# A change to a kernel

A Trainium2 kernel in raw Bass. Each change is traced through the code before it is run; then its result is given, and at the end why.

## The inputs

From the reference program:

~~~python
D_MODEL = 1024
BATCH = 1
SEQ = 512
DEPTH = 1
MEM_LEN = 256
HG_HEADS = 4
HG_KEY_DIM = 128
HG_VAL_DIM = 128
HG_KW = HG_HEADS * HG_KEY_DIM
HG_VW = HG_HEADS * HG_VAL_DIM
HG_CHUNK = 64
ATT_Q_HEADS = 8
ATT_KV_HEADS = 2
ATT_GROUP = ATT_Q_HEADS // ATT_KV_HEADS
ATT_HEAD_DIM = 64
ATT_QW = ATT_Q_HEADS * ATT_HEAD_DIM
ATT_KVW = ATT_KV_HEADS * ATT_HEAD_DIM
WINDOW = 128
ATT_BLOCK = 128
ROPE_THETA = 500000.0
ROT_DIM = ATT_HEAD_DIM // 4
MEM_HEADS = 4
MEM_HEAD_DIM = D_MODEL // MEM_HEADS
D_FF = 2816
CONV_WIDTH = 3
NORM_EPS = 1e-6
IN_SPLITS = (HG_KW, HG_KW, HG_KW, HG_VW, HG_VW, ATT_QW, ATT_KVW, ATT_KVW, D_MODEL, D_MODEL)
IN_COLS = sum(IN_SPLITS)
SPLIT_IDX = [int(c) for c in np.cumsum(IN_SPLITS)[:-1]]
DEPTH_2 = 2
N_EVEN = (DEPTH_2 + 1) // 2
N_ODD = DEPTH_2 // 2
POOL_WINDOWS = (2, 4, 8, 16)
POOL_GROUPS = len(POOL_WINDOWS)
POOL_DIM = D_MODEL // 2
POOL_GROUP_DIM = POOL_DIM // POOL_GROUPS
MLA_HEADS = 8
QK_NOPE_DIM = D_MODEL // 16
Q_BLOCK = 128
def setup_inputs(seed=0):
    out = dict(first_inputs(seed))
    for name, value in second_inputs(seed + 1).items():
        if name != "x":
            out[name + "_2"] = value
    return out
def setup_inputs(seed=0):
    import zlib
    import numpy as np
    out = dict(_drawn_inputs(seed))
    spreads = {}
    factors = {'norm_mix': 3.517,
     'hg_norm': 5.359,
     'attn_sink': 64.0,
     'norm_mem': 8.0,
     'norm_mem_kv': 8.0,
     'norm_ffn': 2.682,
     'conv_b': 7.71,
     'a_q_a_norm_2': 8.0,
     'a_kv_a_norm_2': 5.766,
     'a_q_head_norm_2': 8.0,
     'a_k_head_norm_2': 8.0,
     'ffn2_norm_2': 7.688,
     'a_pool_scale_2': 7.448}
    for name, (base, spread) in spreads.items():
        noise = np.random.default_rng([zlib.crc32(name.encode()), seed]).standard_normal(out[name].shape)
        drawn = base * np.exp(spread * noise) if base else spread * noise
        out[name] = __import__('jax').numpy.asarray(drawn.astype(out[name].dtype))
    for name, factor in factors.items():
        out[name] = (out[name] * factor).astype(out[name].dtype)
    return out
~~~

## The kernel

This version passes the check below. Parts that the changes do not touch are left out, as marked.

~~~python
from contextlib import ExitStack
import numpy as np
import concourse.bass as bass
from concourse import mybir
F32 = mybir.dt.float32
F32R = mybir.dt.float32r
U8 = mybir.dt.uint8
I32 = mybir.dt.int32
ALU = mybir.AluOpType
ACT = mybir.ActivationFunctionType
AX = mybir.AxisListType
P = 128
S = 512
# ... lines 14 to 21 left out
WIN_HEADS, WIN_KV, WIN_D = 8, 2, 64
WIN_TILES = WIN_HEADS // 2
MEM_HEADS, MEM_D = 4, 256
MLA_HEADS, MLA_NOPE, MLA_ROPE, MLA_V = 8, 64, 32, 64
# ... lines 26 to 31 left out
PHASES = [
    ("qf", 6, 12), ("v", 2, 4), ("gq", 4, 8), ("kv_a", 1, 2), ("merge", 12, 32), ("mix_out", 4, 8),
# ... lines 34 to 42 left out
C0, T0 = {}, {}
_c = _t = 0
for _name, _n, _m in PHASES:
    C0[_name], T0[_name] = _c, _t
# ... lines 47 to 53 left out
for _name, _n in [("norm_mix", 8), ("norm_mem", 8), ("norm_mem_kv", 8), ("norm_ffn", 8), ("final_norm", 8),
                  ("ffn1_0", 8), ("ffn1_1", 8), ("mix_0", 8), ("mix_1", 8), ("ffn2_0", 8), ("ffn2_1", 8),
                  ("hg_norm", 4), ("conv_b", 22), ("conv_w0", 22), ("conv_w1", 22), ("conv_w2", 22),
                  ("q_a_norm", 3), ("kv_a_norm", 2), ("q_head", 1), ("k_head", 1), ("pool_scale", 4),
# ... lines 58 to 75 left out
def past(n):
    return n + 1
def free(ap, offset, dims):
    return bass.AP(tensor=ap.tensor, offset=ap.offset + offset, ap=[ap.ap[0]] + dims)
def build(nc, stream, x_in, mem_in, pos_in, par_in, const_in, out):
    ctx = ExitStack()
    with ctx:
# ... lines 83 to 90 left out
        H_AT, XH_AT, XL_AT = take(KT * TILE), take(KT * TILE), take(KT * TILE)
# ... lines 92 to 123 left out
        att_hi = place("att_hi", hid(34), [P, WIN_TILES, S], F32R)
        att_lo = place("att_lo", hid(38), [P, WIN_TILES, S], F32R)
# ... lines 126 to 133 left out
        qa = place("qa", hid(0), [P, WIN_TILES, S])
# ... lines 135 to 187 left out
        k_h = place("k_h", XL_AT, [P, MLA_HEADS, S])
# ... lines 189 to 228 left out
        va_hi_ready, k_hi_ready, k_ready, wa_qhi, wT_hi_ready = (
            sem("va_hi_ready"), sem("k_hi_ready"), sem("k_ready"), sem("wa_qhi"), sem("wT_hi_ready"))
        wa_q, wa_scores, wa_s, wa_max, wa_exp, wa_den, wa_p, wa_turned, wa_pT, wa_o, wa_hi, att_ready = (
            sem("wa_q"), sem("wa_scores"), sem("wa_s"), sem("wa_max"), sem("wa_exp"), sem("wa_den"), sem("wa_p"),
# ... lines 233 to 283 left out
        def walk(engine, n, body, first=0):
            with engine.Fori(first, n) as it:
# ... lines 286 to 309 left out
        def _(act):
# ... lines 311 to 392 left out
            def ls_tail(it):
                for level in range(1, 8):
                    w = 1 << (level - 1)
                    for e in range(2):
# ... lines 397 to 399 left out
                        else:
                            act.wait_ge(ls_o, past(it * 2))
# ... lines 402 to 405 left out
                    if level == 2:
                        split_hi((C0["gq"] + 2, it * 2))
                        act.wait_ge(acc_evac, it * 4 + (T0["gq"] + 2))
                        act.activation(rows(g_silu, it * 2, 2), rows(g_silu, it * 2, 2), ACT.Silu).then_inc(g_ready, 1)
                for e in range(2):
                    a = A[e][:, :, :]
                    act.wait_ge(ls_scores, it * 2 * LEVELS + 2 * 8 + e + 1)
                    act.activation(free(a, P, [[1280, 2], [384, 2], [1, P]]),
                                   ps[:, 4 + 2 * e, :].rearrange("p (a b n) -> p a b n", a=2, b=2), ACT.Copy).then_inc(ls_cross, 1)
                for e in range(2):
                    act.wait_ge(ls_scores, it * 2 * LEVELS + 2 * 9 + e + 1)
                    act.activation(A[e][:, 0:2, 256:512], ps[:, 5 + 2 * e, :].rearrange("p (a n) -> p a n", a=2),
                                   ACT.Copy).then_inc(ls_cross, 1)
                    act.activation(A[e][:, 2:4, 0:256], ps[:, e, :].rearrange("p (a n) -> p a n", a=2),
                                   ACT.Copy).then_inc(ls_cross, 1)
                for e in range(2):
                    act.wait_ge(ls_o, past(it * 2 + e + 1))
                    act.activation(KK[e][:, 0, :], ps[:, 5 + 2 * e, :], ACT.Square).then_inc(ls_sq, 1)
                for e in range(2):
                    act.wait_ge(ls_ss, it * 2 + e + 1)
                    act.activation(KK[e][:, 1, :], ps[:, 4 + 2 * e, :], ACT.Sqrt, bias=pc("eps", 0), scale=1.0 / HK).then_inc(ls_std, 1)
                split_hi((C0["gq"] + 3, it * 2))
                for e in range(2):
                    act.wait_ge(ls_norm, it * 8 + 4 * e + 4)
                    act.activation(row(rec_hi, it * 2 + e), TA[e][:, :, :].rearrange("p a n -> p (a n)"), ACT.Copy).then_inc(ls_hi, 1)
            walk(act, 2, ls_tail)
            act.wait_ge(rec_ready, past(HEADS))
            act.dma_start(band[:, :, :], cc("band", 4 * 384).rearrange("p (a n) -> p a n", a=4)).then_inc(const_landed, 16)
            act.dma_start(perm1[:, :], cc("perm1", P)).then_inc(const_landed, 16)
            act.wait_ge(chunk_done, C0["kv_a"] + 1)
            act.activation(va_hi[:, :, :], ps[:, (T0["kv_a"] + 1) % 4, :].rearrange("p (a n) -> p a n", a=BLK), ACT.Copy).then_inc(va_hi_ready, 1)
            split_hi((C0["kv_a"] + 2, 0))
            def q_round(j):
                act.activation(q_hi[:, :], row(qa, j), ACT.Copy).then_inc(wa_qhi, 1)
            def exponentials(j, p):
                act.wait_ge(wa_max, j * 4 + (2 * p + 2))
                for n in range(BLK):
                    act.activation(w_s[p][:, n, :], w_s[p][:, n, :], ACT.Exp, bias=small[:, 4 * p + n:4 * p + n + 1],
                                   accum_out=small[:, 8 + 4 * p + n:9 + 4 * p + n])
                act.activation(small[:, 16 + 4 * p:20 + 4 * p], small[:, 4 * p:4 * p + 4], ACT.Exp,
                               bias=pc("sink", j + 4 * p)).then_inc(wa_exp, 1)
            def divided(j, p):
                act.wait_ge(wa_den, j * 4 + (2 * p + 2))
                act.wait_ge(wa_exp, j * 2 + (p + 1))
                for n in range(BLK):
                    ins = act.activation(w_s[p][:, n, :], w_s[p][:, n, :], ACT.Copy, scale=small[:, 24 + 4 * p + n:25 + 4 * p + n])
                ins.then_inc(wa_p, 1)
            def wa_tile(j, last=False):
                if not last:
                    act.wait_ge(wa_scores, j * 2 + 2)
                    q_round(j + 1)
                for p in range(2):
                    half = slice(64 * p, 64 * p + 64)
                    act.wait_ge(wa_turned, j * 2 + (p + 1))
                    act.activation(wT_hi[:, 0:2, 0:384], ps[:, 4:6, 0:384], ACT.Copy)
                    act.activation(wT_hi[:, 2, :], ps[:, 6, :], ACT.Copy).then_inc(wT_hi_ready, 1)
                    if not (last and p == 1):
                        exponentials(j + p, 1 - p)
                        divided(j + p, 1 - p)
                    act.wait_ge(wa_o, j * 2 + (p + 1))
                    act.activation(row(att_hi, j)[half], ps[half, 7, :], ACT.Copy).then_inc(wa_hi, 1)
            act.wait_ge(rot_step, 3)
            act.activation(k_hi[:, :], k_pad[:, :], ACT.Copy).then_inc(k_hi_ready, 1)
            act.wait_ge(rot_step, 3 * 2)
            q_round(0)
            exponentials(0, 0)
            divided(0, 0)
            act.wait_ge(rot_step, 3 * 5)
            walk(act, WIN_TILES - 1, wa_tile)
            wa_tile(WIN_TILES - 1, last=True)
            act.wait_ge(att_ready, past(2 * WIN_TILES))
            act.dma_start(mem_raw[:, :, :], mem_in).then_inc(mem_landed, 16)
            c0, t0 = C0["merge"], T0["merge"]
            def merge(it):
                for j in range(2):
                    t = it * 16 + (t0 + 8 * j)
                    n = it * 4 + 2 * j
                    split_hi((c0 + 2 + 3 * j, it * 6))
                    for e in range(2):
                        act.wait_ge(acc_evac, t + e + 1)
                        act.activation(gate_b[:, e, 0:S], gate_b[:, e, 0:S], ACT.Sigmoid).then_inc(gate_sig, 1)
                    split_hi((c0 + 3 + 3 * j, it * 6))
                    for e in range(2):
                        act.wait_ge(acc_evac, t + e + 3)
                        act.activation(up_b[:, e, :], up_b[:, e, :], ACT.Sigmoid).then_inc(gate_sig, 1)
                    split_hi((c0 + 4 + 3 * j, it * 6))
                    for e in range(2):
                        act.wait_ge(mrg_sum, n + e + 1)
                        act.activation(row(mrg_hi, n + e), up_b[:, e, :], ACT.Copy).then_inc(mrg_hi_ready, 1)
            walk(act, 2, merge)
            act.wait_ge(mem_stat, 1)
            act.activation(mem_r, ps[:, 5, 0:MEM], ACT.Sqrt, bias=pc("eps", 0), scale=1.0 / D).then_inc(mem_std, 1)
            for k in range(KT):
                act.wait_ge(mem_n, k + 1)
                act.activation(mem_hi[:, k, :], mem_t[:, k % 2, :], ACT.Copy).then_inc(mem_hi_ready, 1)
            residual("mix_out")
            def mem_chunks(name, to):
                c0, t0, n0 = C0[name], T0[name], 0 if name == "mem_k" else 4
                def step(it):
# ... lines 505 to 568 left out
                split_hi((c0 + j + 2, 0))
            for i in range(5):
                act.wait_ge(acc_evac, T0["a_in"] + i + 1)
                act.activation(lat_q2[:, i, :], lat[:, i, :], ACT.Square).then_inc(lat_sq, 1)
            split_hi((c0 + 5, 0))
            for i in range(2):
                act.wait_ge(lat_stat, i + 1)
                act.activation(lat_r[:, i, :], ps[:, 5 + i, :], ACT.Sqrt, bias=pc("eps", 0),
                               scale=1.0 / (Q_LORA if i == 0 else KV_LORA)).then_inc(lat_std, 1)
            for i in range(5):
                act.wait_ge(lat_n, i + 1)
                act.activation(lat_hi[:, i, :], lat[:, i, :], ACT.Copy).then_inc(lat_hi_ready, 1)
            split_hi((c0 + 6, 0))
            act.wait_ge(chunk_done, C0["mla"])
            act.wait_ge(acc_evac, T0["a_in"] + 6)
            act.activation(k_h[MLA_NOPE:MLA_QK, :, :], free(lat[MLA_NOPE:MLA_QK, 5, :], 0, [[0, MLA_HEADS], [1, S]]),
                           ACT.Copy).then_inc(kr_copied, 1)
            split_hi((c0 + 7, 0))
            def head_rows(w):
                act.wait_ge(hd_rstd, w + 1)
                if w:
                    act.wait_ge(sp_ready, 8)
                act.activation(hd_rhi[0:8, :], hd_r[w][0:8, :], ACT.Copy).then_inc(hd_rhi_ready, 1)
                act.wait_ge(hd_rsplit, w + 1)
                def heads(it):
                    for e in range(2):
                        own = ident[0:8, bass.ds(it * 2 + e, 1)]
                        act.wait_ge(la_spread, past(it * 2 + 8 * w))
                        act.activation(sp_hi[e][0:8, :], hd_rhi[0:8, :].bitcast(F32), ACT.Copy, scale=own)
                        act.activation(sp_lo[e][0:8, :], hd_rlo[0:8, :].bitcast(F32), ACT.Copy, scale=own).then_inc(sp_ready, 1)
                walk(act, MLA_HEADS // 2, heads)
            for w, src in enumerate((q_h, k_h)):
                for i in range(MLA_HEADS):
                    act.wait_ge(acc_evac, T0["mla"] + (i + 1 if w == 0 else 12 + i // 2 + 1))
                    if w == 1:
                        act.wait_ge(kr_copied, 1)
                    if 8 * w + i >= 2:
                        act.wait_ge(hd_stat, 8 * w + i - 1)
                    act.activation(hd_q[i % 2][0:MLA_QK, :], src[0:MLA_QK, i, :], ACT.Square).then_inc(hd_sq, 1)
                act.wait_ge(hd_stat, 8 * w + 8)
                act.activation(hd_r[w][0:8, :], ps[0:8, 4 + w, :], ACT.Sqrt, bias=par[0:8, COL["eps"]:COL["eps"] + 1],
                               scale=1.0 / MLA_QK).then_inc(hd_std, 1)
                if w == 0:
                    for g in range(4):
                        act.wait_ge(pool_step, 8 + g + 1)
                        act.activation(pl_hi[:, g, :], u_p[:, g, PAD:PAD + S], ACT.Copy).then_inc(pl_hi_ready, 1)
# ... lines 615 to 623 stand in the diff
            def exponentials(v, e):
                act.wait_ge(la_max, 2 * v + 2)
                for n in range(BLK):
                    b, c = CAUSAL_AT[n + 1]
                    w = (n + 1) * P
                    ins = act.activation(l_p[e][:, b, c:c + w], ps[:, 3 * e + b, c:c + w], ACT.Exp, bias=small[:, 4 * e + n:4 * e + n + 1],
                                         scale=MLA_QK ** -0.5, accum_out=small[:, 8 + 4 * e + n:9 + 4 * e + n])
                ins.then_inc(la_exp, 1)
            def divided(v, e):
                act.wait_ge(la_den, v + 1)
                act.wait_ge(la_exp, v + 1)
                for n in range(BLK):
                    b, c = CAUSAL_AT[n + 1]
                    w = (n + 1) * P
                    ins = act.activation(l_p[e][:, b, c:c + w], l_p[e][:, b, c:c + w], ACT.Copy, scale=small[:, 24 + 4 * e + n:25 + 4 * e + n])
                ins.then_inc(la_p, 1)
            def out_hi(it, e):
                act.wait_ge(la_o, it * 2 + (e + 1))
# ... lines 642 to 651 stand in the diff
            exponentials(1, 1)
            divided(0, 0)
            mla_heads(0, first=True)
            walk(act, MLA_HEADS // 2 - 1, mla_heads, 1)
            mla_heads(MLA_HEADS // 2 - 1, last=True)
            out_hi(MLA_HEADS // 2 - 1, 1)
            residual("a_out")
            stat(NS0["a_out"])
            up("up2")
            residual("down2")
            stat(NS0["down2"])
            up("up3")
            residual("down3")
            stat(NS0["down3"])
            c0 = C0["c_in"]
            def conv_mix(it):
                for j in range(2):
                    for k in range(3):
                        split_hi((c0 + 2 + 3 * j + k, it * 6))
                    for e in range(2):
                        act.wait_ge(cz_ready, it * 4 + 2 * j + e + 1)
                        act.activation(row(cc_hi, it * 4 + 2 * j + e), cv[:, e, :], ACT.Copy).then_inc(cc_hi_ready, 1)
            walk(act, 2, conv_mix)
            residual("c_out")
            stat(NS0["c_out"])
            up("up4")
            residual("down4")
        @block.vector
        def _(dve):
            for at_start in (rec_ready, wa_s, wa_pT, att_ready, mo_ready, la_sin, cat1_ready, mrg_ready, f_ready):
                dve.sem_inc(at_start, 1)
            def split_lo(c):
                n, reg = c
                if isinstance(reg, int) and n + reg >= CHUNKS:
                    return
                slot = n % 2
                dve.wait_ge(hi_ready, reg + (n + 1))
                dve.tensor_tensor(w_lo[slot][:, :], stage[slot][:, :], w_hi[slot][:, :].bitcast(F32),
                                  ALU.subtract).then_inc(lo_ready, 1)
            def norm_rstd(n):
                dve.wait_ge(std_ready, n + 1)
                dve.reciprocal(rstd[:, :], ssum[:, :]).then_inc(rstd_ready, 1)
                dve.wait_ge(rstd_ready, n + 1)
            def residual(name):
                r0, t0, c0, n0 = XR0[name], T0[name], C0[name], N0[name]
                gain, scale = FOLLOWED[name], SCALE[name]
                per = 6 if name.startswith("down") else 2
                def step(it):
                    for pair in range(2):
                        last = c0 + (pair + 1) * (per // 2) - 1
                        for k in range(per // 2 - 1):
                            dve.wait_ge(chunk_done, it * per + (c0 + pair * (per // 2) + k + 1))
                            split_lo((c0 + 2 + pair * (per // 2) + k, it * per))
# ... lines 705 to 709 left out
                        split_lo((last + 2, it * per))
# ... lines 711 to 721 left out
            def up(name):
                c0, t0, f0, conv = C0[name], T0[name], FT * UPS[name], name == "up0"
                def step(it):
# ... lines 725 to 727 left out
                    split_lo((c0 + 2, it * 2))
                    dve.wait_ge(f_ready, past(it * 2 + f0))
# ... lines 730 to 744 left out
                    split_lo((c0 + 3, it * 2))
# ... lines 746 to 754 left out
            split_lo((0, 0))
# ... lines 756 to 765 left out
            split_lo((1, 0))
# ... lines 767 to 784 left out
            def qf_step(it):
                for j in range(2):
# ... lines 787 to 789 left out
                    split_lo((c0 + j + 2, it * 2))
# ... lines 791 to 811 left out
            for j in range(2):
# ... lines 813 to 817 left out
                split_lo((C0["v"] + j + 2, 0))
# ... lines 819 to 825 left out
            def ls_heads(it):
                def init(e):
                    f = 2 * e + 4
                    dve.wait_ge(ls_o, past(it * 2))
# ... lines 830 to 854 left out
                for level in range(9):
# ... lines 856 to 861 left out
                            dve.tensor_tensor(a_diag, s4, free(ident, 0, [[0, BLK], [1, P]]), ALU.mult).then_inc(ls_diag, 1)
                            continue
                        update(level, e)
                        if level < 8:
                            dve.copy_predicated(a_diag, free(ls_mask[:, level - 1, :], 0, [[0, BLK], [1, P]]), s4).then_inc(ls_diag, 1)
                    if level == 3:
                        split_lo((C0["gq"] + 2, it * 2))
                for e in range(2):
                    o = TA[e][:, :, :].rearrange("p a n -> p (a n)")
                    r = KK[e][:, 1, :]
                    dve.wait_ge(ls_std, it * 2 + e + 1)
                    dve.reciprocal(r, r).then_inc(ls_norm, 1)
                    dve.wait_ge(ls_norm, it * 8 + 4 * e + 1)
                    dve.tensor_tensor(o, ps[:, 5 + 2 * e, :], r, ALU.mult).then_inc(ls_norm, 1)
                    dve.wait_ge(ls_norm, it * 8 + 4 * e + 2)
                    dve.tensor_scalar(o, o, pc("hg_norm", it * 2 + e), None, ALU.mult).then_inc(ls_norm, 1)
                    dve.wait_ge(ls_norm, it * 8 + 4 * e + 3)
                    dve.wait_ge(g_ready, it + 1)
                    dve.tensor_tensor(o, o, row(g_silu, it * 2 + e), ALU.mult).then_inc(ls_norm, 1)
                dve.wait_ge(chunk_done, it * 2 + (C0["gq"] + 2))
                for e in range(2):
                    dve.tensor_scalar(row(qa, it * 2 + e), ps[:, (T0["gq"] + 2 + e) % 4, :], 1.0, None, ALU.mult).then_inc(acc_evac, 1)
                split_lo((C0["gq"] + 3, it * 2))
                for e in range(2):
                    dve.wait_ge(ls_hi, it * 2 + e + 1)
                    dve.tensor_tensor(row(rec_lo, it * 2 + e), TA[e][:, :, :].rearrange("p a n -> p (a n)"),
                                      row(rec_hi, it * 2 + e).bitcast(F32), ALU.subtract).then_inc(rec_ready, 1)
            walk(dve, 2, ls_heads)
            rot = [0]
            def rotate(target):
                i = rot[0]
                rot[0] += 1
                dve.wait_ge(perm_done, i + 1)
                dve.wait_ge(rope1_ready, 3)
                if i:
                    dve.wait_ge(rot_step, 3 * i)
                dve.tensor_tensor(rot_t[:, :], ps[:, 4 + i % 4, :], rope_s[:, :], ALU.mult).then_inc(rot_step, 1)
                dve.tensor_tensor(target, target, rope_c[:, :], ALU.mult).then_inc(rot_step, 1)
                dve.wait_ge(rot_step, 3 * i + 2)
                dve.tensor_tensor(target, target, rot_t[:, :], ALU.add).then_inc(rot_step, 1)
            t0 = T0["kv_a"]
            dve.wait_ge(chunk_done, C0["kv_a"] + 1)
            dve.wait_ge(pad_ready, 1)
            dve.tensor_copy(k_pad[:, P:P + S], ps[:, t0 % 4, :]).then_inc(acc_evac, 1)
            dve.wait_ge(va_hi_ready, 1)
            dve.tensor_tensor(va_lo[:, :, :], ps[:, (t0 + 1) % 4, :].rearrange("p (a n) -> p a n", a=BLK), va_hi[:, :, :].bitcast(F32),
# ... lines 908 to 914 stand in the diff
            def maxima(j, p):
                mx, nm = small[:, 56 + 4 * p:60 + 4 * p], small[:, 4 * p:4 * p + 4]
                u1 = j * 2 + (p + 1)
                dve.wait_ge(wa_scores, past(u1))
                dve.scalar_tensor_tensor(w_s[p][:, :, :], ps[:, 0:4, 0:384], WIN_D ** -0.5, band[:, :, :], ALU.mult, ALU.add).then_inc(wa_s, 1)
                dve.wait_ge(wa_s, past(u1))
                dve.tensor_reduce(mx, w_s[p][:, :, :], AX.X, ALU.max).then_inc(wa_max, 1)
                dve.wait_ge(wa_max, j * 4 + (2 * p + 1))
                dve.tensor_scalar(nm, mx, pc("sink", j + 4 * p), -1.0, ALU.max, ALU.mult).then_inc(wa_max, 1)
            def denominators(j, p):
                d, es, rd = small[:, 8 + 4 * p:12 + 4 * p], small[:, 16 + 4 * p:20 + 4 * p], small[:, 24 + 4 * p:28 + 4 * p]
                dve.wait_ge(wa_exp, j * 2 + (p + 1))
                dve.tensor_tensor(rd, d, es, ALU.add).then_inc(wa_den, 1)
                dve.wait_ge(wa_den, j * 4 + (2 * p + 1))
                dve.reciprocal(rd, rd).then_inc(wa_den, 1)
            def wa_tile(j, last=False):
                for p in range(2):
                    half = slice(64 * p, 64 * p + 64)
                    dve.wait_ge(wT_hi_ready, j * 2 + (p + 1))
                    dve.tensor_tensor(wT_lo[:, 0:2, 0:384], ps[:, 4:6, 0:384], wT_hi[:, 0:2, 0:384].bitcast(F32), ALU.subtract)
                    dve.tensor_tensor(wT_lo[:, 2, :], ps[:, 6, :], wT_hi[:, 2, :].bitcast(F32), ALU.subtract).then_inc(wa_pT, 1)
                    if not (last and p == 1):
                        denominators(j + p, 1 - p)
                    if not last:
# ... lines 939 to 949 stand in the diff
            def merge(it):
                for j in range(2):
                    t = t0 + 8 * j
                    n = it * 4 + 2 * j
                    c = c0 + 3 * j
                    dve.wait_ge(chunk_done, it * 6 + (c + 1))
                    for e in range(2):
                        dve.tensor_copy(gate_b[:, e, 0:S], ps[:, (t + e) % 4, :]).then_inc(acc_evac, 1)
                    split_lo((c + 2, it * 6))
                    dve.wait_ge(chunk_done, it * 6 + (c + 2))
                    dve.wait_ge(mrg_ready, past(n))
                    for e in range(2):
                        dve.tensor_copy(up_b[:, e, :], ps[:, (t + 2 + e) % 4, :]).then_inc(acc_evac, 1)
                    split_lo((c + 3, it * 6))
                    dve.wait_ge(chunk_done, it * 6 + (c + 3))
                    for e in range(2):
                        dve.wait_ge(gate_sig, it * 8 + (4 * j + e + 1))
                        dve.tensor_tensor(gate_b[:, e, 0:S], gate_b[:, e, 0:S], ps[:, (t + 4 + e) % 4, :], ALU.mult).then_inc(acc_evac, 1)
                    for e in range(2):
                        dve.wait_ge(gate_sig, it * 8 + (4 * j + 2 + e + 1))
                        dve.tensor_tensor(up_b[:, e, :], up_b[:, e, :], ps[:, (t + 6 + e) % 4, :], ALU.mult).then_inc(acc_evac, 1)
                    split_lo((c + 4, it * 6))
                    for e in range(2):
                        dve.wait_ge(acc_evac, it * 16 + (t + 6 + e + 1))
                        dve.tensor_tensor(up_b[:, e, :], up_b[:, e, :], gate_b[:, e, 0:S], ALU.add).then_inc(mrg_sum, 1)
                    for e in range(2):
                        dve.wait_ge(mrg_hi_ready, n + e + 1)
                        dve.tensor_tensor(row(mrg_lo, n + e), up_b[:, e, :], row(mrg_hi, n + e).bitcast(F32), ALU.subtract).then_inc(mrg_ready, 1)
            walk(dve, 2, merge)
            dve.wait_ge(mem_std, 1)
            dve.reciprocal(mem_r, mem_r).then_inc(mem_std, 1)
            dve.wait_ge(mem_std, 2)
            for k in range(KT):
                if k >= 2:
                    dve.wait_ge(mem_ready, k - 1)
                dve.scalar_tensor_tensor(mem_t[:, k % 2, :], mem_raw[:, k, :], pc("norm_mem_kv", k), mem_r, ALU.mult, ALU.mult).then_inc(mem_n, 1)
                dve.wait_ge(mem_hi_ready, k + 1)
                dve.tensor_tensor(mem_lo(k), mem_t[:, k % 2, :], mem_hi[:, k, :].bitcast(F32), ALU.subtract).then_inc(mem_ready, 1)
            residual("mix_out")
            def mem_chunks(name, to, hi):
                c0, t0, n0 = C0[name], T0[name], 0 if name == "mem_k" else 4
                def step(it):
                    for j in range(2):
                        b = (t0 + 2 * j) % 4
                        i = it * 2 + j
                        dve.wait_ge(mem_kv, i + n0 + 1)
                        dve.wait_ge(chunk_done, i + (c0 + 1))
                        dve.tensor_tensor(to(i), ps[:, b:b + 2, 0:MEM], hi(i).bitcast(F32), ALU.subtract).then_inc(acc_evac, 2)
                        split_lo((c0 + j + 2, it * 2))
# ... lines 999 to 1003 left out
            def q_split(u):
# ... lines 1005 to 1012 left out
                split_lo((c2 + u + 2, 0))
# ... lines 1014 to 1020 left out
            def denominators(u):
                e = u % 2
                dve.wait_ge(ma_exp, u + 1)
                dve.reciprocal(small[:, 24 + 4 * e:28 + 4 * e], small[:, 8 + 4 * e:12 + 4 * e]).then_inc(ma_den, 1)
            q_split(0)
            maxima(0)
            denominators(0)
            for u in range(MEM_HEADS):
# ... lines 1029 to 1039 left out
                if more:
                    denominators(u + 1)
# ... lines 1042 to 1062 left out
            def a_in(j):
# ... lines 1064 to 1068 left out
                split_lo((c0 + j + 2, 0))
# ... lines 1070 to 1082 left out
            def mla_evac(i):
# ... lines 1084 to 1092 left out
                elif i < 16:
                    dve.tensor_copy(k_h[0:MLA_NOPE, 2 * (i - 12), :], src[0:MLA_NOPE])
                    ins = dve.tensor_copy(k_h[0:MLA_NOPE, 2 * (i - 12) + 1, :], src[MLA_NOPE:2 * MLA_NOPE])
                else:
                    ins = dve.tensor_scalar(u_p[:, i - 16, PAD:PAD + S], src, pc("pool_scale", i - 16), None, ALU.mult)
                ins.then_inc(acc_evac, 1)
            def head_norms(w, src, gain):
                def added(it):
                    for e in range(2):
                        n = it * 2 + (8 * w + e + 1)
                        tile = row(src, it * 2 + e)[0:MLA_QK]
                        dve.wait_ge(la_sin, past(n))
                        dve.wait_ge(la_cos, n)
                        dve.tensor_tensor(tile, tile, hd_t[e][0:MLA_QK, :], ALU.add).then_inc(la_rot, 1)
                def heads(it, first=False):
                    for e in range(2):
                        tile = row(src, it * 2 + e)[0:MLA_QK]
                        dve.wait_ge(la_spread, past(it * 2 + (8 * w + e + 1)))
                        dve.scalar_tensor_tensor(tile, tile, par[0:MLA_QK, COL[gain]:COL[gain] + 1], ps[0:MLA_QK, 4 + e, :],
                                                 ALU.mult, ALU.mult).then_inc(la_norm, 1)
                    if not first:
                        added(it - 1)
                        dve.wait_ge(la_rot, it * 2 + 8 * w)
                    for e in range(2):
                        dve.wait_ge(la_swap, it * 2 + (8 * w + e + 1))
                        dve.tensor_tensor(hd_t[e][0:MLA_QK, :], ps[0:MLA_QK, 6 + e, :], rope_s[0:MLA_QK, :], ALU.mult).then_inc(la_sin, 1)
                heads(0, first=True)
                walk(dve, MLA_HEADS // 2, heads, 1)
                added(MLA_HEADS // 2 - 1)
                dve.wait_ge(la_rot, 8 * (w + 1))
            def head_rstd(w):
                dve.wait_ge(hd_std, w + 1)
                dve.reciprocal(hd_r[w][0:8, :], hd_r[w][0:8, :]).then_inc(hd_rstd, 1)
            def head_rsplit(w):
                dve.wait_ge(hd_rstd, w + 1)
                dve.wait_ge(hd_rhi_ready, w + 1)
                dve.tensor_tensor(hd_rlo[0:8, :], hd_r[w][0:8, :], hd_rhi[0:8, :].bitcast(F32), ALU.subtract).then_inc(hd_rsplit, 1)
            for i in range(8):
                mla_evac(i)
            split_lo((C0["mla"] + 2, 0))
            for i in range(8, 16):
                mla_evac(i)
            head_rstd(0)
            for g in range(4):
                dve.wait_ge(pl_hi_ready, g + 1)
                dve.tensor_tensor(pl_lo[:, g, :], u_p[:, g, PAD:PAD + S], pl_hi[:, g, :].bitcast(F32), ALU.subtract).then_inc(pl_ready, 1)
            head_rstd(1)
            head_rsplit(0)
            for i in range(16, 20):
# ... lines 1142 to 1151 stand in the diff
            def cols(e):
                return (small[:, 56 + 4 * e:60 + 4 * e], small[:, 4 * e:4 * e + 4], small[:, 8 + 4 * e:12 + 4 * e],
                        small[:, 24 + 4 * e:28 + 4 * e])
            def maxima(v, e):
                mx, nm, _, _ = cols(e)
                dve.wait_ge(la_scores, v + 1)
                wide = free(ps[:, 3 * e, :], 3 * P, [[3 * P, 3], [1, P]])
                dve.tensor_tensor(wide, wide, free(causal, 0, [[0, 3], [1, P]]), ALU.add)
                one = ps[:, 3 * e + 1, 3 * P:4 * P]
                dve.tensor_tensor(one, one, causal, ALU.add).then_inc(la_mask, 1)
                dve.wait_ge(la_mask, v + 1)
                for n in range(BLK):
                    b, c = CAUSAL_AT[n + 1]
                    ins = dve.tensor_reduce(mx[:, n:n + 1], ps[:, 3 * e + b, c:c + (n + 1) * P], AX.X, ALU.max)
                ins.then_inc(la_max, 1)
                dve.wait_ge(la_max, 2 * v + 1)
                dve.tensor_scalar(nm, mx, -(MLA_QK ** -0.5), None, ALU.mult).then_inc(la_max, 1)
            def denominators(v, e):
                _, _, d4, rd = cols(e)
                dve.wait_ge(la_exp, v + 1)
                dve.reciprocal(rd, d4).then_inc(la_den, 1)
            def turned(v, e):
                dve.wait_ge(la_turned, v + 1)
                dve.tensor_copy(l_pT[e][:, 0:2, :], ps[:, 3 * e:3 * e + 2, :])
                dve.tensor_copy(l_pT[e][:, 2, 0:2 * P], ps[:, 3 * e + 2, 0:2 * P]).then_inc(la_pT, 1)
            def out_lo(it, e):
                half = slice(64 * e, 64 * e + 64)
                dve.wait_ge(la_hi, it * 2 + (e + 1))
                dve.tensor_tensor(row(cat_lo[1], it)[half], ps[half, 6 + e, :], row(cat_hi[1], it)[half].bitcast(F32), ALU.subtract).then_inc(cat1_ready, 1)
            def mla_heads(it, first=False, last=False):
                for e in range(2):
                    turned(it * 2 + e, e)
                    if not (last and e == 1):
                        denominators(it * 2 + (e + 1), 1 - e)
                    if not (first and e == 0):
                        out_lo(it - 1 if e == 0 else it, 1 - e)
                    if not last:
                        maxima(it * 2 + (e + 2), e)
            maxima(0, 0)
            maxima(1, 1)
            denominators(0, 0)
            mla_heads(0, first=True)
            walk(dve, MLA_HEADS // 2 - 1, mla_heads, 1)
            mla_heads(MLA_HEADS // 2 - 1, last=True)
            out_lo(MLA_HEADS // 2 - 1, 1)
            residual("a_out")
# ... lines 1198 to 1206 left out
            def conv_mix(it):
                for j in range(2):
                    for k, target in enumerate((cg, cu, ch)):
# ... lines 1210 to 1213 left out
                        split_lo((c3 + 3 * j + k + 2, it * 6))
# ... lines 1215 to 1233 left out
        def _(pool):
# ... lines 1235 to 1264 left out
            def ls_copies(it):
                for e in range(2):
                    pool.wait_ge(ls_o, past(it * 2))
# ... lines 1268 to 1281 left out
            pool.wait_ge(rec_ready, past(HEADS))
            pool.memset(k_pad[:, 0:P], 0.0)
            pool.memset(k_pad[:, P + S:P + S + P], 0.0).then_inc(pad_ready, 1)
            def q_rest(j):
                pool.wait_ge(wa_qhi, j + 1)
                pool.tensor_tensor(q_lo[:, :], row(qa, j), q_hi[:, :].bitcast(F32), ALU.subtract).then_inc(wa_q, 1)
            walk(pool, WIN_TILES, q_rest)
# ... lines 1289 to 1330 left out
            def head_norms(w, src):
                pool.wait_ge(pool_step, 12)
                def heads(it):
                    for e in range(2):
                        n = it * 2 + (8 * w + e + 1)
                        tile = row(src, it * 2 + e)[0:MLA_QK]
                        pool.wait_ge(la_swap, n)
                        pool.tensor_tensor(tile, tile, rope_c[0:MLA_QK, :], ALU.mult).then_inc(la_cos, 1)
                walk(pool, MLA_HEADS // 2, heads)
            head_norms(0, q_h)
            head_norms(1, k_h)
# ... lines 1342 to 1353 left out
            def mla_copies(it, first=False, last=False):
# ... lines 1355 to 1357 left out
                for e in range(2):
                    v_copy(it, e, not first)
            q_copy(0, 0, False)
            q_copy(1, 1, False)
            mla_copies(0, first=True)
# ... lines 1363 to 1383 left out
        def _(pe):
            for at_start in (ls_o, la_spread, wa_scores):
                pe.sem_inc(at_start, 1)
            def products(out_ap, w, x, first, last):
                (wh, wl), (xh, xl) = w, x
                pe.matmul(out_ap, wh, xh, start=first, stop=False)
# ... lines 1390 to 1421 left out
            def down(name):
                c0, t0, f0 = C0[name], T0[name], FT * UPS["up" + name[4:]]
                def pair(j, it):
                    t = t0 + 2 * j
                    for i in range(3):
# ... lines 1427 to 1430 left out
                        for k in range(8 * i, min(8 * i + 8, FT)):
                            if j == 0:
                                pe.wait_ge(f_ready, past(f0 + k + 1))
# ... lines 1434 to 1505 left out
            c, t = C0["kv_a"], T0["kv_a"]
# ... lines 1507 to 1520 left out
            swap(0, T0["kv_a"], k_pad[:, P:P + S])
            for i in range(WIN_TILES):
                swap(1 + i, T0["gq"] + 4 * (i // 2) + 2 + i % 2, qa[:, i, :])
            pe.wait_ge(acc_evac, T0["merge"])
            pe.wait_ge(k_ready, 1)
            def scores(j, p, first=False):
                half = slice(64 * p, 64 * p + 64)
                pe.wait_ge(wa_q, j + 1)
                if not first:
                    pe.wait_ge(wa_s, past(j * 2 + p))
# ... lines 1531 to 1533 left out
                mm.then_inc(wa_scores, 1)
# ... lines 1535 to 1542 left out
            def values(j, p):
                pe.wait_ge(wa_pT, past(j * 2 + (p + 1)))
                pe.wait_ge(att_ready, past(j * 2 + p))
# ... lines 1546 to 1558 left out
            scores(0, 0, first=True)
            scores(0, 1)
            pe.wait_ge(rot_step, 3 * 5)
            walk(pe, WIN_TILES - 1, wa_tile)
            wa_tile(WIN_TILES - 1, last=True)
            c0, t0 = C0["merge"], T0["merge"]
            pe.wait_ge(rec_ready, past(HEADS))
            pe.wait_ge(att_ready, past(2 * WIN_TILES))
# ... lines 1567 to 1609 left out
            def turn(u):
                pe.wait_ge(ma_p, u + 1)
                if u:
                    pe.wait_ge(mo_ready, past(2 * u))
# ... lines 1614 to 1679 left out
            def head_norms(w, src):
                def heads(it):
                    for e in range(2):
                        n = it * 2 + (8 * w + e + 1)
                        pe.wait_ge(sp_ready, n)
                        out_ap = ps[0:MLA_QK, 4 + e, :]
                        pe.matmul(out_ap, ones_r[0:8, :], sp_hi[e][0:8, :], start=True, stop=False)
                        pe.matmul(out_ap, ones_r[0:8, :], sp_lo[e][0:8, :], start=False, stop=True).then_inc(la_spread, 1)
                    for e in range(2):
                        n = it * 2 + (8 * w + e + 1)
                        pe.wait_ge(la_norm, n)
                        pe.wait_ge(la_sin, past(it * 2 + 8 * w))
                        pe.matmul(ps[0:MLA_QK, 6 + e, :], perm2[0:MLA_QK, 0:MLA_QK], row(src, it * 2 + e)[0:MLA_QK],
                                  start=True, stop=True).then_inc(la_swap, 1)
                walk(pe, MLA_HEADS // 2, heads)
# ... lines 1695 to 1701 left out
            head_norms(0, q_h)
            head_norms(1, k_h)
            pe.wait_ge(la_rot, 16)
            pe.wait_ge(acc_evac, T0["a_out"])
            def scores(v, e, reused=True):
# ... lines 1707 to 1709 left out
                for n in range(BLK):
                    b, at_col = CAUSAL_AT[n + 1]
                    w = (n + 1) * P
                    mm = pe.matmul(ps[:, 3 * e + b, at_col:at_col + w], q_c[e][0:MLA_QK, n * P:(n + 1) * P], row(k_h, v)[0:MLA_QK, 0:w],
# ... lines 1714 to 1724 left out
            def values(v, e, reused=True):
                pe.wait_ge(la_pT, v + 1)
                pe.wait_ge(la_v, v + 1)
                if reused:
                    pe.wait_ge(cat1_ready, past(v - 1))
# ... lines 1730 to 1734 left out
            def mla_heads(it, first=False, last=False):
                for e in range(2):
                    turn(it * 2 + e, e)
                    if not (first and e == 0):
                        values(it * 2 + (e - 1), 1 - e, not first)
# ... lines 1740 to 1743 left out
            mla_heads(0, first=True)
# ... lines 1745 to 1759 left out
            pe.wait_ge(cat1_ready, past(MLA_HEADS))
# ... lines 1761 to 1796 left out
def _stream(a):
# ... lines 1798 to 1801 left out
    order = np.concatenate([np.arange(WIN_D) + WIN_D * hd for j in range(WIN_TILES) for hd in (j, j + WIN_TILES)])
# ... lines 1803 to 1836 left out
def _params(a):
# ... lines 1838 to 1853 left out
    put("k_head", a["a_k_head_norm_2"][0][:, None])
# ... lines 1855 to 1927 left out
~~~

## The check

Each version is built for the chip and then run in the instruction-level simulator with its race detector on. The run must end, and the outputs must be finite and agree with the reference within bounds. A version can fail by a data race, a semaphore race, a deadlock, NaN or inf, wrong values, a read of memory that it has not written, or a refusal by the build. The simulator fills memory that was never written with NaN and refuses most reads of bytes that still belong to an earlier tile.

## Change 1, to the kernel above

~~~diff
--- before.py
+++ after.py
@@ -615,9 +615,9 @@
             act.wait_ge(acc_evac, T0["mla"] + 16)
             act.activation(ones_r[0:8, :], ones[0:8, 0:MLA_QK], ACT.Copy)
             head_rows(0)
+            head_rows(1)
             split_hi((c0 + 8, 0))
             split_hi((c0 + 9, 0))
-            head_rows(1)
             for g in range(4):
                 act.wait_ge(acc_evac, T0["mla"] + 16 + g + 1)
                 act.activation(cat_hi[0][:, g, :], u_p[:, g, PAD:PAD + S], ACT.Copy).then_inc(cat0_hi, 1)
@@ -642,10 +642,10 @@
                 act.activation(row(cat_hi[1], it)[64 * e:64 * e + 64], ps[64 * e:64 * e + 64, 6 + e, :], ACT.Copy).then_inc(la_hi, 1)
             def mla_heads(it, first=False, last=False):
                 for e in range(2):
+                    if not (first and e == 0):
+                        out_hi(it - 1 if e == 0 else it, 1 - e)
                     if not (last and e == 1):
                         divided(it * 2 + (e + 1), 1 - e)
-                    if not (first and e == 0):
-                        out_hi(it - 1 if e == 0 else it, 1 - e)
                     if not last:
                         exponentials(it * 2 + (e + 2), e)
             exponentials(0, 0)
@@ -908,7 +908,6 @@
                               ALU.subtract).then_inc(acc_evac, 1)
             rotate(k_pad[:, P:P + S])
             rotate(qa[:, 0, :])
-            split_lo((C0["kv_a"] + 2, 0))
             dve.wait_ge(k_hi_ready, 1)
             dve.tensor_tensor(k_lo[:, :], k_pad[:, :], k_hi[:, :].bitcast(F32), ALU.subtract).then_inc(k_ready, 1)
             dve.wait_ge(const_landed, 32)
@@ -939,11 +938,13 @@
                         maxima(j + 1, p)
                     dve.wait_ge(wa_hi, j * 2 + (p + 1))
                     dve.tensor_tensor(row(att_lo, j)[half], ps[half, 7, :], row(att_hi, j)[half].bitcast(F32), ALU.subtract).then_inc(att_ready, 1)
+            rotate(qa[:, 1, :])
             maxima(0, 0)
+            for i in range(2, WIN_TILES):
+                rotate(qa[:, i, :])
+            denominators(0, 0)
             maxima(0, 1)
-            denominators(0, 0)
-            for i in range(1, WIN_TILES):
-                rotate(qa[:, i, :])
+            split_lo((C0["kv_a"] + 2, 0))
             walk(dve, WIN_TILES - 1, wa_tile)
             wa_tile(WIN_TILES - 1, last=True)
             c0, t0 = C0["merge"], T0["merge"]
@@ -1142,10 +1143,10 @@
                 mla_evac(i)
             dve.wait_ge(rope2_landed, 64)
             head_norms(0, q_h, "q_head")
+            head_rsplit(1)
+            head_norms(1, k_h, "k_head")
             split_lo((C0["mla"] + 3, 0))
             split_lo((C0["mla"] + 4, 0))
-            head_rsplit(1)
-            head_norms(1, k_h, "k_head")
             for g in range(4):
                 dve.wait_ge(cat0_hi, g + 1)
                 dve.tensor_tensor(cat_lo[0][:, g, :], u_p[:, g, PAD:PAD + S], cat_hi[0][:, g, :].bitcast(F32), ALU.subtract).then_inc(cat0_ready, 1)
~~~

### Trace

1. The diff, hunk by hunk.
 - a: ACT `head_rows(1)` moves ahead of `split_hi` of c0+8 and c0+9. Touches hd_rhi, sp_hi/sp_lo, w_hi, sp_ready, hi_ready.
 - b: ACT `mla_heads` runs `out_hi` before `divided`. Touches banks 6/7, l_p, la_hi, la_p.
 - c: DVE drops `split_lo((C0["kv_a"] + 2, 0))` from between the rotation of row 0 and the k_lo subtract.
 - d: DVE prologue becomes rotate 1, `maxima(0, 0)`, rotate 2 and 3, `denominators(0, 0)`, `maxima(0, 1)`, then that `split_lo`. Touches qa, w_s, small, banks 0-3, rot_step, wa_s, wa_max, wa_den.
 - e: DVE `head_rsplit(1)` and `head_norms(1)` move ahead of `split_lo` mla+3 and mla+4.

2. Hunks a and e: can the two engines block each other? ACT `head_rows(1)` needs hd_rstd 2. DVE runs `head_rstd(1)` before `head_norms(0, ...)`, so that arrives. ACT needs sp_ready 8, which its own first `head_rows` supplies. It then posts hd_rhi_ready 2; DVE `head_rsplit(1)` takes that and posts hd_rsplit 2. PE goes from `head_norms(0, q_h)` straight to `head_norms(1, k_h)`. Overwriting hd_rlo is safe: DVE has passed la_spread past(8), which follows sp_ready 8 and ACT's reads. The weight splits keep their order on each engine, only later. The bodies of `split_hi` and the loader are left out; no printed line wants those chunks sooner.

3. Hunk b: does `out_hi` wait on something that its own later `divided` feeds? Take unit u = 1 (it=0, e=1): `out_hi(0, 0)` needs la_o 1, from `values(0)`, which PE issues after `turn(1)`. The body of `turn` is left out; if it needs la_p 2, `divided(1, 1)` posted that in the previous ACT step. `values(0)` needs la_pT 1 from DVE `turned(0)`, an earlier DVE step. A middle unit u=4: `out_hi` of unit 3 needs `values(3)` after `turn(4)`; `divided(4)` ran at step 3. At the last trip, u=7, `out_hi` of unit 6 needs `turn(7)`, fed at step 6. No cycle appears, and la_p now comes after la_hi, which only tightens the order.

4. Hunk c: the moved `split_lo` still runs before the merge phase's `split_lo(c + 2)`, so the sequence of lo_ready is unchanged. PE consumes merge chunks after `pe.wait_ge(att_ready, past(2 * WIN_TILES))`. It closes on the printed lines.

5. Hunk d, progress. ACT waits for rot_step 6, then `q_round(0)`. Pool posts wa_q 1. `scores(0, 0)` raises wa_scores from its starting 1 to 2. DVE rotates row 1 (rot_step 9), and `maxima(0, 0)` passes on past(1) = 2. It raises wa_s to 2, which releases `scores(0, 1)` (wa_s past(1) = 2), whose completion raises wa_scores to 3. Rotations 2 and 3 bring rot_step to 15. `exponentials(0, 0)` needs wa_max 2, which is present, and `denominators(0, 0)` brings wa_den to 2. No deadlock.

6. Hunk d, operand reuse: what keeps q_hi and q_lo alive for `scores(0, 1)`? Both halves p of tile 0 share one q_hi and q_lo. ACT `wa_tile(0)` starts with `act.wait_ge(wa_scores, j * 2 + 2)`, that is 2, then `q_round(1)` overwrites all of q_hi. PE starts this semaphore at 1, so 2 means only `scores(0, 0)` is done; both halves would be 3.

7. Was some other edge covering it? In the old order `maxima(0, 1)`, which waits for wa_scores past(2) = 3, stood ahead of `denominators(0, 0)`. ACT `divided(0, 0)` waits for wa_den 2, so ACT knew that `scores(0, 1)` had completed. In the new order `denominators(0, 0)` precedes `maxima(0, 1)`, so wa_den 2 carries only wa_scores 2.

8. Remaining waits on ACT before `q_round(1)`: rot_step 15, wa_max 2, wa_exp 1 (its own), wa_den 2, wa_scores 2. All can be met before `scores(0, 1)` finishes. wa_turned is waited for only after `q_round(1)`. The Trainium skill's overview says that engines run in parallel and synchronize only through semaphores. So the ACT write of q_hi and PE's read in `scores(0, 1)` are unordered. Pool follows: `q_rest(1)` waits only for wa_qhi 2 and overwrites q_lo, also unordered with that read. The matmul lines 1531 to 1533 are left out, but q_hi and q_lo are the operands that `pe.wait_ge(wa_q, j + 1)` guards.

9. Later trips: at j=1 the wait is 4, one short of both halves (5). `wa_o` 2 from trip 0 stands in front of it on ACT; whether PE issues `scores(1, 1)` before `values(0, 1)` is in left-out lines. The change does not alter that.

10. Forecast: hunks a, b, c and e close. Hunk d removes the only printed edge that ordered `scores(0, 1)` before `q_round(1)`. The detector should report a data race on q_hi (or q_lo), whatever the values turn out to be, since no semaphore supplies the order.

Verdict before the run: it fails with a data race (chance of passing: 5 in 100).

### Result

The version failed with a data race.

~~~text
RaceCondition: Single-core race (core 0)
WRITE(q_hi_98) without proper synchronization with prior op READ(q_hi_98) which is PE instruction #992, but this WRITE is only synchronized with PE instructions through #990.
Prior Instruction I-7456 :  PE Matmult out=[dt.float32@ps_set:[[4096, 128], [1, 384]]] in=[dt.float32r@k_lo_93_set+49152:[[768, 64], [1, 384]], dt.float32r@q_hi_98_set+32768:[[512, 64], [1, 128]]] start_tensor_calc=False stop_tensor_calc=False tile_size=(64, 128) tile_position=(64, 0) 
Current Instruction I-545 : ACT Activation out=[dt.float32r@q_hi_98_set:[[512, 128], [1, 512]]] in=[dt.float32@qa_90_set:R[Activation_tmp_543][[2048, 128], [1, 512]], 0, 1, 0] func=ActivationFunctionType.Copy  update:S[wa_qhi]++1
~~~

## Trying a fix

Steps 6 to 8 found it. The message's write is ACT `q_round(1)` on `q_hi`. Its prior read, PE #992, takes partitions 64 up of `k_lo` and `q_hi`, so it belongs to `scores(0, 1)`; the ordering reaches only #990. A wait for 3 supplies the missing edge.

~~~diff
--- before.py
+++ after.py
@@ -453,5 +453,5 @@
             def wa_tile(j, last=False):
                 if not last:
-                    act.wait_ge(wa_scores, j * 2 + 2)
+                    act.wait_ge(wa_scores, past(j * 2 + 2))
                     q_round(j + 1)
                 for p in range(2):
~~~

Waiting for 3, 5 and 7 puts both halves before each `q_round`; Pool's write of `q_lo` follows through `wa_qhi`. `scores(0, 1)` needs only `wa_s` 2, already supplied by `maxima(0, 0)`, so the first wait cannot block. The next increment needs `wa_q`, which follows the wait. In later trips `maxima(j, 0)`, from DVE's previous trip, precedes the wait's need, though PE's tile order is left out. The other risk is a fault hidden in the later hunks. Chance of passing: 88 in 100.

The patched version passed the check.

The pass bears out the cause: with the wait at `past(j * 2 + 2)` the race is gone, and no second fault shows. The patched version was not run on a chip. The patch cures the fault and keeps all five hunks, none of which was tested alone. It gives up nothing that was correct: `q_round(j + 1)` must not overlap `scores(j, 1)`, which still reads `q_hi`. The forecast's remark on later trips rests on PE's left-out `wa_tile`.

## Why change 1 failed

The deciding rule is the Trainium skill's overview: engines run in parallel and synchronize only through semaphores. Before the change two routes protected `q_hi`: `wa_den` 2, as step 7 says, and `act.wait_ge(rot_step, 3 * 5)`, because the rotations of rows 1 to 3 also stood behind `maxima(0, 1)` on DVE. Both are lost. A chip is exposed to the same unordered overwrite, with wrong scores possible; not run on a chip.

The trace in hindsight. The forecast was right. Steps 6 to 8 decided it: the wait of 2 against 3 for both halves, the old route through `wa_den`, and the list of waits left on ACT.

Two statements are false. Step 10 calls the lost edge the only printed one. In the old order `rot_step` 15, which ACT waits for before the walk, also came after `maxima(0, 1)` on DVE, so step 7 missed a second route. Hunk d removes both, so the forecast stands. Step 3 says that hunk b only tightens the order. The swap also loosens it: `la_hi` of one unit used to follow `divided` of the unit two further on ACT, and now it does not carry that. Nothing failed by it in the patched run.

Recounted: `rot_step` 6, 9 and 15, `wa_scores` 2 and 3, `wa_den` 2, and 4 against 5 at j = 1 all agree with the code.

Steps 2, 3, 8 and 9 touched left-out lines (`split_hi`, `turn`, the score matmuls, PE's `wa_tile`). The message shows operands of one score matmul, `k_lo` and `q_hi`. The patched version keeps hunks a, b, c, d and e and passes, so those doubts are settled for the check, for the hunks together. The `q_lo` overwrite named in step 8 is also ordered there, through `wa_qhi`.

To carry over. When a wait on one semaphore is moved behind an increment of another, list which later overwrites relied on that increment to carry it. Then recount, from the value at which the counter starts, whether the overwriter's own wait or another edge that remains covers the last reader of the buffer.
